# A change to a kernel

A Trainium2 kernel in raw Bass. Each change is traced through the code before it is run; then its result is given, and at the end why.

## The inputs

From the reference program:

~~~python
D_MODEL = 1024
BATCH = 1
SEQ = 256
DEPTH = 1
CHUNK = 64
N_ATTN_HEADS = 8
HEAD_DIM = 64
ATTN_WIDTH = N_ATTN_HEADS * HEAD_DIM
CONV_GROUPS = 8
CONV_WIDTH_CH = 512
CONV_K = 3
Q_BLOCK = 128
FFN_HIDDEN = int(math.ceil(8 * D_MODEL / 3 / 256) * 256)
RMS_EPS = 1e-6
_COLS = [ATTN_WIDTH, ATTN_WIDTH, ATTN_WIDTH, N_ATTN_HEADS,
         CONV_WIDTH_CH, CONV_WIDTH_CH, CONV_WIDTH_CH,
         D_MODEL, D_MODEL]
IN_COLS = sum(_COLS)
_SPLITS = list(np.cumsum(_COLS)[:-1])
MEM_LEN = 256
RET_HEADS = 4
RET_HEAD_DIM = 128
RET_WIDTH = RET_HEADS * RET_HEAD_DIM
DIFF_HEADS = 4
DIFF_HALF_DIM = 64
DIFF_V_DIM = 2 * DIFF_HALF_DIM
DIFF_WIDTH = DIFF_HEADS * DIFF_V_DIM
MIX_WIDTH = RET_WIDTH + DIFF_WIDTH
IN_COLS_2 = 4 * RET_WIDTH + 3 * DIFF_WIDTH
MEM_HEADS = 4
MEM_HEAD_DIM = D_MODEL // MEM_HEADS
D_FF = 2816
CHUNK_2 = 128
EPS = 1e-6
NEG_BIG = -1e30
_drawn_inputs = setup_inputs
def setup_inputs(seed=0):
    out = dict(first_inputs(seed))
    for name, value in second_inputs(seed + 1).items():
        if name != "x":
            out[name + "_2"] = value
    return out
def setup_inputs(seed=0):
    import zlib
    import numpy as np
    out = dict(_drawn_inputs(seed))
    spreads = {}
    factors = {'norm_ffn1_2': 8.0,
     'norm_mix_2': 4.164,
     'ret_norm_2': 8.0,
     'diff_q_norm_2': 8.0,
     'diff_k_norm_2': 8.0,
     'diff_norm_2': 64.0,
     'norm_mem_q_2': 8.0,
     'norm_mem_kv_2': 8.0,
     'mem_q_norm_2': 8.0,
     'mem_k_norm_2': 8.0,
     'norm_ffn2_2': 26.08,
     'norm_out_2': 8.384}
    for name, (base, spread) in spreads.items():
        noise = np.random.default_rng([zlib.crc32(name.encode()), seed]).standard_normal(out[name].shape)
        drawn = base * np.exp(spread * noise) if base else spread * noise
        out[name] = __import__('jax').numpy.asarray(drawn.astype(out[name].dtype))
    for name, factor in factors.items():
        out[name] = (out[name] * factor).astype(out[name].dtype)
    return out
~~~

## The kernel

This version passes the check below. Parts that the changes do not touch are left out, as marked.

~~~python
from contextlib import ExitStack
import concourse.bass as bass
from concourse import mybir
F32 = mybir.dt.float32
F32R = mybir.dt.float32r
ALU = mybir.AluOpType
ACT = mybir.ActivationFunctionType
AX = mybir.AxisListType.X
P = 128
T = 256
D = 1024
KD = D // P
# ... lines 13 to 18 left out
Q, K, V, GB, GC, HC, GATE_C, GATE_A = 0, 2, 4, 6, 8, 10, 12, 16
BR0, BR1, OUT1, MEMK = 20, 22, 24, 28
FFN = [32, 67, 128]
MEMV = [65, 100]
DQ, DK, DV, RQ, RK, RV, RG = 102, 104, 106, 108, 110, 112, 114
OUT2, MEMQ, OUTM = 116, 120, 124
# ... lines 25 to 31 stand in the diff
    for i, c in enumerate(chunks):
        b = (first + i) % 2
        BEFORE[c] = next((x for x in reversed(BANK) if BANK[x] == b), None)
        BANK[c] = b
        FREED[c] = sum((x in BY_ACT) == (c in BY_ACT) for x in BANK)
through_banks(range(Q, BR0))
through_banks(range(MEMK, MEMK + 4))
through_banks(range(MEMV[0], MEMV[0] + 2))
through_banks(range(MEMV[1], MEMV[1] + 2))
through_banks(range(DQ, RG + 2))
through_banks(range(MEMQ, MEMQ + 4))
for f in range(2):
    AFTER_FFN[MEMV[f]] = AFTER_FFN[MEMV[f] + 1] = f
S_FFN0, S_FFN1, S_MIX2, S_MEMQ, S_FFN2, S_OUT = range(6)
LAST = [OUT1 + 4, FFN[0] + FFN_CHUNKS, FFN[1] + FFN_CHUNKS, OUT2 + 4, OUTM + 4, FFN[2] + FFN_CHUNKS]
N_X0, N_MEM, N_POST0, N_FFN0, N_POST1, N_FFN1, N_MIX2, N_MEMQ, N_FFN2, N_OUT = range(10)
# ... lines 48 to 54 left out
G_FFN1, G_MIX2, G_MEMQ, G_MEMKV, G_FFN2 = 32, 40, 48, 56, 64
CONV, RETN, DIFN, MQN, MKN, DQN, DKN, LAMQ, LAMK, BF = 80, 92, 93, 94, 96, 98, 99, 100, 101, 102
C_ID, C_ONE, C_HALVES, C_TRI, C_CAUSAL, C_END = 0, 128, 256, 384, 640, 896
def build(nc, a, out):
    with ExitStack() as ctx:
        def sb(name, shape, dt=F32):
            return ctx.enter_context(nc.sbuf_tensor(name, shape, dt))
        def sem(name):
            return ctx.enter_context(nc.semaphore(name))
# ... lines 64 to 66 left out
        x_n = sb("x_n", [P, 2, D])
        act_both = sb("act_both", [P, KD, 2, T], F32R)
        act_hi, act_lo = act_both[:, :, 0, :], act_both[:, :, 1, :]
# ... lines 70 to 89 left out
        const = sb("const", [P, C_END])
        table = sb("table", [P, 8, T])
        par_rows = sb("par_rows", [P, P])
        par = sb("par", [P, P])
        first_rows = sb("first_rows", [KD, P])
        first_gain = sb("first_gain", [P, KD])
        wf = sb("wf", [P, KD, 8])
# ... lines 97 to 102 left out
        idle = L0[:, 0, :]
# ... lines 104 to 119 left out
        sel = table[:, 0:4, :].rearrange("p a b -> p (a b)").rearrange("p (h m) -> p h m", h=8)
# ... lines 121 to 123 left out
        wf_hi4, wf_lo4 = (w.rearrange("p k (g n) -> p k g n", g=4)[:, :, :, 0:8] for w in (wf_hi, wf_lo))
        wf4 = wf[:, :, None, :].to_broadcast([P, KD, 4, 8])
        alibi, decay = table[:, 0:4, :], table[:, 4:8, :]
        k_sq = [gate[:, 4 + 2 * t:6 + 2 * t, :].rearrange("p a b -> p (a b)") for t in range(2)]
        k_n = [gate[:, 2 * t:2 * t + 2, :].rearrange("p a b -> p (a b)") for t in range(2)]
# ... lines 129 to 138 left out
        ident = const[:, C_ID:C_ID + P]
# ... lines 140 to 157 left out
        up_banks, gate_banks = (ctx.enter_context(nc.psum_tensor(n, [P, 2, 512], F32)) for n in ("up_banks", "gate_banks"))
        bank = [x[:, i, :] for x in (up_banks, gate_banks) for i in range(2)]
        bank += [ctx.enter_context(nc.psum_tensor(f"bank{i}", [P, 512], F32))[:, :] for i in range(4, 8)]
        pair = [b.rearrange("p (a t) -> p a t", a=2) for b in bank]
        quad = [b.rearrange("p (a t) -> p a t", a=4) for b in bank]
        UP, SUM, AUX, ACC = 0, 2, 3, 4
        gate_halves, up_halves = (x[:, :, :].rearrange("p m (s t) -> p m t s", s=2) for x in (gate_banks, up_banks))
        SCORES, TURN, VALUES = (ACC, ACC + 1, UP, UP + 1), (ACC + 2, SUM, SUM, UP), (ACC + 3, AUX, AUX, UP + 1)
        DIFF_OUT, RET_OUT = (ACC + 3, SUM), (SUM, AUX)
        x_landed, const_landed, par_landed = sem("x_landed"), sem("const_landed"), sem("par_landed")
        ident_landed = sem("ident_landed")
        gain_landed, gain_turned, gain_done = sem("gain_landed"), sem("gain_turned"), sem("gain_done")
        wf_landed, mem_landed, table_landed = sem("wf_landed"), sem("mem_landed"), sem("table_landed")
        landed = [sem(f"landed{i}") for i in range(RING)]
        half_landed, half_hi_done, half_lo_done = sem("half_landed"), sem("half_hi_done"), sem("half_lo_done")
        idle_ready = sem("idle_ready")
        hi_done, lo_done, used = sem("hi_done"), sem("lo_done"), sem("used")
        tokens_done = sem("tokens_done")
        up_free, up_free_act = sem("up_free"), sem("up_free_act")
# ... lines 177 to 180 left out
        kscaled_done, k_turned, k_done = sem("kscaled_done"), sem("k_turned"), sem("k_done")
        zeroed, par_turned, par_ready = sem("zeroed"), sem("par_turned"), sem("par_ready")
        x_turned, x_done = sem("x_turned"), sem("x_done")
# ... lines 184 to 190 stand in the diff
        rn_done, rt_done, rhi_done, rlo_done = sem("rn_done"), sem("rt_done"), sem("rhi_done"), sem("rlo_done")
        wf_hi_done, wf_lo_done = sem("wf_hi_done"), sem("wf_lo_done")
        fz_done, fexp_done, fln_done = sem("fz_done"), sem("fexp_done"), sem("fln_done")
# ... lines 194 to 211 left out
        w_in, w_in2 = a["w_in"][0], a["w_in_2"][0]
        def wait_read(engine, c):
            engine.wait_ge(up_free_act if c in BY_ACT else up_free, FREED[c])
        def token_result(engine, c, t):
            if t == 0:
                engine.wait_ge(tokens_done, TOKEN_PAIRS.index(c) + 1)
            else:
                engine.wait_ge(used, c + 2)
            return bank[UP + BANK[c + t]]
# ... lines 221 to 226 left out
        def of_x(x, q):
            return x[:, q % 2, 512 * (q // 2):512 * (q // 2) + 512]
        def parameters(engine):
            engine.wait_ge(zeroed, 1)
            def rows(r, n, src, cols=P, at=0):
                engine.dma_start(par_rows[r:r + n, at:at + cols], src).then_inc(par_landed, 16)
# ... lines 233 to 248 left out
        def store(engine, t, j):
            cols = slice(512 * j, 512 * j + 512)
            engine.dma_start(out[0, P * t:P * t + P, cols], m_n[:, t, cols]).then_inc(stored, 16)
        @block.sync
        def _(sp):
            def slot(c):
                return c % RING
            def free(c):
                if isinstance(c, int) and c < RING:
                    return
                sp.wait_ge(lo_done, c - RING + 1)
# ... lines 260 to 269 left out
            def wholes(c, w, col, n):
                for i in range(n):
                    whole(c + i, w, col + 256 * i, slot(c + i))
            def norm_rows(name):
                sp.dma_start(gain_rows[:, :], a[name][0:1, :].to_broadcast([P, D])).then_inc(rows_landed, 16)
# ... lines 275 to 277 left out
            def feed_forward(base, w_g, g_col, w_u, u_col, w_d):
                whole(base, w_g, g_col, slot(base))
                whole(base + 1, w_u, u_col, slot(base + 1))
                with sp.Fori(0, PAIRS - 2) as t:
# ... lines 282 to 284 left out
                    whole(c + 2, w_u, t * 256 + (u_col + 256), slot(base + 4))
                last = base + FFN_CHUNKS - 1
                whole(last - 3, w_g, (PAIRS - 1) * 256 + g_col, slot(last - 3))
# ... lines 288 to 303 stand in the diff
            sp.wait_ge(pv_done, 4)
            norm_rows("norm_mix_post")
            for j in range(4):
                rows(OUT1 + j, a["w_out"][0], 256 * j, 2, 0, D, slot(OUT1 + j))
            token_pair(MEMK, a["mem_w_kv_2"][0], 0)
            token_pair(MEMK + 2, a["mem_w_kv_2"][0], 512)
            sp.wait_ge(m_gained, 4)
            norm_rows("norm_ffn_post")
            feed_forward(FFN[0], a["w_gate_up"][0], 0, a["w_gate_up"][0], HID, a["w_down"][0])
            token_pair(MEMV[0], a["mem_w_kv_2"][0], D)
            feed_forward(FFN[1], a["ffn1_w1_2"][0], 0, a["ffn1_w3_2"][0], 0, a["ffn1_w2_2"][0])
            token_pair(MEMV[1], a["mem_w_kv_2"][0], D + 512)
            for c, col in ((DQ, 2048), (DK, 2560), (DV, 3072), (RQ, 0), (RK, 512), (RV, 1024), (RG, 1536)):
# ... lines 317 to 325 left out
            sp.wait_ge(m_gained, 8)
            sp.wait_ge(pv_done, 6)
            norm_rows("norm_out_2")
            feed_forward(FFN[2], a["ffn2_w1_2"][0], 0, a["ffn2_w3_2"][0], 0, a["ffn2_w2_2"][0])
            for t, j in ((1, 0), (0, 0), (1, 1)):
                sp.wait_ge(nat_done[t], j + 1)
                store(sp, t, j)
            sp.wait_ge(stored, 64)
        @block.tensor
        def _(pe):
            def three(dst, w, lo_w, x, lo_x, first, last, group=True):
                pe.matmul(dst, w, x, start=first, stop=False, skip_group_check=not group)
                pe.matmul(dst, w, lo_x, start=False, stop=False, skip_group_check=not group)
                return pe.matmul(dst, lo_w, x, start=False, stop=last, skip_group_check=not group)
# ... lines 340 to 342 left out
            def up_bank_free(c):
                if c in AFTER_FFN:
                    pe.wait_ge(up_read, PAIRS * AFTER_FFN[c] + PAIRS)
                elif BEFORE[c] is not None:
                    wait_read(pe, BEFORE[c])
            def up_product(dst, place, hi, lo, ready=None, base=0, halves=False, between=None):
                wh = w_hi[:, place, :].rearrange("p (k n) -> p k n", k=KD)
# ... lines 350 to 355 stand in the diff
                else:
                    for k in range(KD):
                        if between is not None and k == 2:
                            between()
# ... lines 360 to 366 left out
            def up(c, hi, lo, ready=None, base=0, between=None):
                up_bank(c)
                up_product(pair[UP + BANK[c]], c % RING, hi, lo, ready, base, between=between)
            def up_tok(c, hi, lo, half, ready=None):
                cc = c + half
                pe.wait_ge(lo_done, cc + 1)
                wh = w_hi[:, cc % RING, :].rearrange("p (k n) -> p k n", k=4)
                wl = w_lo[:, cc % RING, :].rearrange("p (k n) -> p k n", k=4)
                for t in range(2):
                    if half == 0:
                        up_bank_free(c + t)
                    xs = slice(t * P, t * P + P)
                    for k in range(4):
                        kk = 4 * half + k
                        if ready is not None and t == 0:
                            pe.wait_ge(ready, kk + 1)
                        mm = three(bank[UP + BANK[c + t]], hi[:, kk, xs], lo[:, kk, xs], wh[:, k, :], wl[:, k, :],
                                   kk == 0, kk == KD - 1)
                    if half and t == 0:
                        mm.then_inc(tokens_done, 1)
                mm.then_inc(used, 1)
            def tokens(c, hi, lo, ready=None):
                up_tok(c, hi, lo, 0, ready)
                up_tok(c, hi, lo, 1, ready)
            def factor_rows(i, to):
                pe.wait_ge(diag_done, i + 1)
                for t in range(2):
                    mm = pe.matmul(bank[to][:, t * P:t * P + P], ones, diag[:, t, :], start=True, stop=True)
                mm.then_inc(rows_done, 1)
            def turn_x(n, h):
                for p in (2 * h, 2 * h + 1):
                    for t in range(2):
                        pe.wait_ge(x_done, 4 * n + 2 * h + max(t, p % 2) + 1)
                        for m in range(2):
                            d0 = (2 * p + m) * P
                            mm = pe.transpose(pair[ACC + p][:, m, t * P:t * P + P], x_n[:, t, d0:d0 + P], ident)
                    mm.then_inc(x_turned, 1)
# ... lines 404 to 474 left out
            def feed_forward(f, prep, norm, banks_before, extra=None, between=None):
# ... lines 476 to 501 left out
                last = base + FFN_CHUNKS - 1
                pe.wait_ge(lo_done, last - 2)
                pe.wait_ge(gate_read, n + PAIRS - 1)
                halves_product(gate_banks, (last - 3) % RING)
                pe.wait_ge(lo_done, last - 1)
                pe.wait_ge(up_read, n + PAIRS - 1)
                halves_product(up_banks, (last - 2) % RING)
                ffn_chunk(last - 1, f, PAIRS - 2, "", (last - 1) % RING)
                ffn_chunk(last, f, PAIRS - 1, "last", last % RING)
                pe.wait_ge(gate_read, n + PAIRS)
            pe.wait_ge(idle_ready, 1)
            for _ in range(10):
                pe.matmul(bank[AUX][:, 0:P], idle, idle, start=True, stop=True)
# ... lines 515 to 535 stand in the diff
            up(K, act_hi, act_lo)
            pe.wait_ge(par_ready, 2)
            pe.matmul(bank[SUM][:, 0:2], ones, lam_p, start=True, stop=True).then_inc(lam_done, 1)
            up(K + 1, act_hi, act_lo)
            pe.wait_ge(wf_lo_done, 1)
            aux(A_F)
            for k in range(KD):
                mm = three(bank[AUX][:, 0:T], wf_hi[:, k, :], wf_lo[:, k, :], act_hi[:, k, :], act_lo[:, k, :],
                           k == 0, k == KD - 1)
            mm.then_inc(aux_done, 1)
            tokens(V, act_hi, act_lo)
            up(GB, act_hi, act_lo)
            up(GB + 1, act_hi, act_lo)
# ... lines 549 to 619 left out
            for b in range(4):
                for m in range(2):
                    for t in range(2):
                        d0 = (2 * b + m) * P
# ... lines 624 to 636 left out
            def turn_keys():
                for h in range(4):
                    pe.wait_ge(kscaled_done, h + 1)
                    for i in range(2):
                        for t in range(2):
                            n0 = (2 * h + i) * P
                            mm = pe.transpose(pair[ACC + h][:, i, t * P:t * P + P], raw_k[:, t, n0:n0 + P], ident)
                    mm.then_inc(k_turned, 1)
            feed_forward(0, 2, N_FFN0, (MEMK + 2, MEMK + 3), turn_keys)
            up_tok(MEMV[0], mix_hi, mix_lo, 0)
            turn_x(S_FFN1, 0)
            turn_x(S_FFN1, 1)
            up_tok(MEMV[0], mix_hi, mix_lo, 1)
            feed_forward(1, 3, N_FFN1, (MEMV[0], MEMV[0] + 1))
            up_tok(MEMV[1], mix_hi, mix_lo, 0)
            turn_x(S_MIX2, 0)
            turn_x(S_MIX2, 1)
            up_tok(MEMV[1], mix_hi, mix_lo, 1)
# ... lines 655 to 661 stand in the diff
                for t in range(2):
                    o = 8 * t + 2 * b
# ... lines 664 to 672 stand in the diff
                mm.then_inc(aux_done, 1)
            up_tok(DV, act_hi, act_lo, 0)
            turn_diff_keys(0)
            up_tok(DV, act_hi, act_lo, 1)
            turn_diff_keys(1)
            wait_read(pe, DQ + 1)
# ... lines 679 to 681 left out
            up(RQ, act_hi, act_lo)
# ... lines 683 to 723 left out
            wait_read(pe, RV + 1)
# ... lines 725 to 734 left out
            def out2(j):
                s = slice((4 + 2 * j) % KD, (4 + 2 * j) % KD + 2)
                down(OUT2 + j, mix_hi[:, s, :], mix_lo[:, s, :], j == 0, acc_done if j == 3 else None,
                     between=turn_first if j == 3 else None)
# ... lines 739 to 766 left out
            def mem_scores(h):
                wait_read(pe, MEMQ + h)
# ... lines 769 to 781 left out
            def mem_values(h):
# ... lines 783 to 787 left out
                for e in range(2):
                    for k in range(2):
                        d0 = (2 * h + e) * P
# ... lines 791 to 793 left out
            def mem_output(h):
                pe.wait_ge(mixlo_done, 8 + 2 * h + 2)
                s = slice(2 * h, 2 * h + 2)
                down(OUTM + h, mix_hi[:, s, :], mix_lo[:, s, :], h == 0, acc_done if h == 3 else None,
                     between=(lambda: turn_x(S_FFN2, 0)) if h == 3 else None)
# ... lines 799 to 824 left out
        def _(act):
            copy, table_exp = ACT.Copy, ACT.Exp
            def hi(c):
                place = c % RING
                act.wait_ge(landed[place], 16 * (c // RING + 1))
                if c >= RING:
                    act.wait_ge(used, c - RING + 1)
                act.activation(w_hi[:, place, :], stage[:, place, :], copy).then_inc(hi_done, 1)
            def hi_in_loop(t, first):
# ... lines 834 to 836 left out
                act.activation(w_hi[:, place, :], stage[:, place, :], copy).then_inc(hi_done, 1)
            def gained(gains, col, turned, after, blocks=range(KD)):
                for b in blocks:
                    act.wait_ge(x_turned, 4 * turned + b // 2 + 1)
                    if b == 0 and after:
                        act.wait_ge(used, after)
                    act.activation(act_hi[:, b, :], pair[ACC + b // 2][:, b % 2, :], copy,
                                   scale=gains[:, col + b:col + b + 1]).then_inc(act_hi_done, 1)
            def warm(function):
                act.activation(small[:, 6:7], eps, function)
            def square(n, q, src):
                if 4 * n + q >= 3:
                    act.wait_ge(ssq_done, 4 * n + q - 2)
                act.activation(scratch[(4 * n + q) % 3], src, ACT.Square, accum_out=square_sums[n][:, q:q + 1]
                               ).then_inc(ssq_done, 1)
            def squares(n, s, quarters=range(4)):
                for q in quarters:
                    act.wait_ge(x_done, 4 * s + q + 1)
                    square(n, q, of_x(x_n, q))
# ... lines 856 to 858 left out
            def deviation(n):
                act.wait_ge(ms_done, n + 1)
                act.activation(deviations[n], mean_sq[n], ACT.Sqrt, bias=eps, scale=1.0 / D).then_inc(std_done, 1)
            def rows_out(n, of):
                act.wait_ge(rows_done, ROWS.index(n) + 1)
                act.activation(rs[:, :], bank[of][:, 0:T], copy).then_inc(rs_done, 1)
# ... lines 865 to 867 left out
            def scaled_tok(c, t, to, r):
                act.activation(to, token_result(act, c, t), copy, scale=r[:, t:t + 1]).then_inc(up_free_act, 1)
# ... lines 870 to 876 left out
            def feed_forward(f):
# ... lines 878 to 881 left out
                def hidden_hi(t, i, after, to):
                    act.wait_ge(h_done, t + (f * PAIRS + i + 1))
                    if after is not None:
                        act.wait_ge(used, after)
                    act.activation(to, h_T, copy).then_inc(ffn_hi_done, 1)
                hidden(0, 0)
                hidden_hi(0, 0, None if f == 0 else FFN[f - 1] + FFN_CHUNKS, ffn_hi[:, :, :])
                with act.Fori(0, PAIRS - 2) as t:
                    hi_in_loop(t, base + 4)
                    hidden(t, 1)
                    hi_in_loop(t, base + 5)
                    hi_in_loop(t, base + 6)
# ... lines 894 to 938 stand in the diff
            hi(5)
            hi(6)
            hi(7)
            act.wait_ge(r_done, N_X0 + 1)
            scaled_tok(V, 0, v_tok[:, 0, :], factors[N_X0])
# ... lines 944 to 948 left out
            scaled_tok(V, 1, v_tok[:, 1, :], factors[N_X0])
            act.wait_ge(table_landed, 64)
            act.activation(sel_r, sel, copy)
# ... lines 952 to 955 left out
            act.activation(negc, bank[AUX][:, T:2 * T], copy, scale=-1.0).then_inc(negc_done, 1)
# ... lines 957 to 962 left out
            def conv_hi(b):
# ... lines 964 to 966 left out
                act.activation(mix_hi[:, b, :], y_T[:, b % 2, :], copy).then_inc(mixhi_done, 1)
            def keep_probs(e, to):
                act.wait_ge(tp_done, e + 1)
                act.activation(to, quad[ACC + (e if e < 6 else e - 6) % 4], copy).then_inc(tp_free, 1)
# ... lines 971 to 986 left out
            act.dma_start(table[:, :, :], a["consts"][:, C_END + 1024:C_END + 3072].rearrange("p (h m) -> p h m", h=8)
                          ).then_inc(table_landed, 16)
            hi(19)
            hi(20)
            for b in range(4):
                act.wait_ge(pv_done, b + 1)
                act.activation(mix_hi[:, 4 + b, :], pair[ACC + b][:, 0, :], copy).then_inc(mixhi_done, 1)
# ... lines 994 to 1002 left out
            for i in range(4):
# ... lines 1004 to 1006 left out
                act.activation(act_hi[:, 2 * i:2 * i + 2, :], gate_c[:, 2 * i:2 * i + 2, :], copy).then_inc(act_hi_done, 2)
            hi(26)
            def key_read(p, t):
                src = token_result(act, MEMK + 2 * p, t)
                if p:
                    wait_read(act, MEMK + t)
# ... lines 1013 to 1016 left out
                act.activation(raw_k[:, t, 512 * p:512 * p + 512], src, copy).then_inc(up_free_act, 1)
            for b in range(KD):
# ... lines 1019 to 1021 left out
                act.activation(mix_hi[:, b, :], pair[b // 2][:, b % 2, :], copy,
                               scale=par[:, G_MEMKV + b:G_MEMKV + b + 1]).then_inc(mem_hi_done, 1)
# ... lines 1024 to 1044 left out
            wait_read(act, MEMK + 3)
# ... lines 1046 to 1067 left out
            rows_out(N_FFN1, ACC)
            hi(70)
            feed_forward(1)
            warm(ACT.Sqrt)
            squares(N_MIX2, S_MIX2)
            gained(par, G_MIX2, 3, FFN[1] + FFN_CHUNKS - 2)
# ... lines 1074 to 1076 left out
            deviation(N_MIX2)
            hi(103)
            hi(104)
            def diff_query(j):
# ... lines 1081 to 1088 stand in the diff
                s = diffk_f[:, 8 * t:8 * t + 8]
                act.activation(s, s, ACT.Sqrt, bias=diffk_eps[:, t:t + 1], scale=1.0 / 64).then_inc(kd_done, 1)
            def diff_keys(t):
                act.wait_ge(aux_done, A_DK[t] + 1)
                act.activation(k_T[:, :, t * P:t * P + P], quad[AUX], copy, scale=par[:, DKN:DKN + 1]).then_inc(aux_free, 1)
            diff_query(0)
            rows_out(N_MIX2, SUM)
# ... lines 1096 to 1112 stand in the diff
            hi(109)
            diff_keys(1)
            scaled_tok(DV, 1, v_tok[:, 1, :], factors[N_MIX2])
            hi(110)
# ... lines 1117 to 1124 left out
            warm(ACT.Sqrt)
# ... lines 1126 to 1131 left out
            def head_deviations(t, to, summed, done):
                act.wait_ge(summed, t + 1)
                s = to[:, 4 * t:4 * t + 4]
                act.activation(s, s, ACT.Sqrt, bias=eps, scale=1.0 / P).then_inc(done, 1)
# ... lines 1136 to 1142 left out
            def diff_hi(t):
                act.wait_ge(dt_done, t + 1)
                if t == 0:
                    act.wait_ge(used, MEMV[1] + 2)
                act.activation(mix_hi[:, 4:8, t * P:t * P + P], quad[AUX], copy, scale=par[:, DIFN:DIFN + 1]).then_inc(dhi_done, 1)
# ... lines 1148 to 1170 left out
            for t in range(2):
                act.wait_ge(y_done, 4 + t + 1)
                act.activation(mix_hi[:, 0:4, t * P:t * P + P], rg_s[:, :, t * P:t * P + P], copy).then_inc(rhi_done, 1)
# ... lines 1174 to 1178 left out
            def query(h):
                src = result(MEMQ + h)
                if h == 2:
                    act.wait_ge(aux_done, A_QMEM[0] + 1)
                act.activation(q_sq[h % 2][:, :, :], src, ACT.Square).then_inc(qsq_done, 1)
                for i in range(2):
                    e = act.activation(mem_T[:, 2 * h + i, :], src[:, i, :], copy, scale=par[:, MQN + i:MQN + i + 1])
                e.then_inc(up_free_act, 1)
# ... lines 1187 to 1200 left out
            def mem_out(h):
                act.wait_ge(tp_done, 9 + h + 1)
                act.activation(p_memT[:, h % 2, :, :], pair[TURN[h]], copy).then_inc(tp_free, 1)
            def mem_hi(h):
# ... lines 1205 to 1207 left out
                act.activation(mix_hi[:, 2 * h:2 * h + 2, :], pair[VALUES[h]], copy).then_inc(mixhi_done, 2)
# ... lines 1209 to 1222 left out
            mem_out(1)
            query_deviation(1)
            mem_hi(0)
# ... lines 1226 to 1231 stand in the diff
            hi(127)
            mem_hi(2)
# ... lines 1234 to 1242 stand in the diff
            rows_out(N_FFN2, ACC)
            hi(131)
            feed_forward(2)
            warm(ACT.Sqrt)
            squares(N_OUT, S_OUT)
            deviation(N_OUT)
            act.wait_ge(r_done, N_OUT + 1)
            act.wait_ge(m_gained, 12)
            for j in range(2):
                y = m_n[:, 0, 512 * j:512 * j + 512]
                act.activation(y, y, copy, scale=factors[N_OUT][:, 0:1]).then_inc(nat_done[0], 1)
# ... lines 1254 to 1256 left out
        def _(dve):
# ... lines 1258 to 1264 left out
            def lo(c):
                place = c % RING
                dve.wait_ge(hi_done, c + 1)
                dve.tensor_tensor(w_lo[:, place, :], stage[:, place, :], w_hi[:, place, :].bitcast(F32),
                                  ALU.subtract).then_inc(lo_done, 1)
            def lo_in_loop(t, first):
                place = first % RING
                dve.wait_ge(hi_done, t * 3 + (first + 1))
                dve.tensor_tensor(w_lo[:, place, :], stage[:, place, :], w_hi[:, place, :].bitcast(F32),
                                  ALU.subtract).then_inc(lo_done, 1)
            def gained(gains, col, prep, blocks=range(KD)):
                for b in blocks:
                    dve.wait_ge(act_hi_done, 8 * prep + b // 2 * 2 + 2)
                    dve.scalar_tensor_tensor(act_lo[:, b, :], pair[ACC + b // 2][:, b % 2, :], gains[:, col + b:col + b + 1],
                                             act_hi[:, b, :].bitcast(F32), ALU.mult, ALU.subtract
                                             ).then_inc(act_lo_done, 1)
# ... lines 1281 to 1294 left out
            def residual(s, q, scale=None):
                src, x = quarter(dve, s, q), of_x(x_n, q)
                if scale is None:
                    dve.tensor_tensor(x, src, x, ALU.add).then_inc(x_done, 1)
                else:
                    dve.scalar_tensor_tensor(x, src, scale, x, ALU.mult, ALU.add).then_inc(x_done, 1)
            def after_norm(n, s, rows):
                dve.wait_ge(rows_landed, 16 * rows)
                for q in range(4):
                    dve.wait_ge(ssq_done, 4 * n + q + 1)
                    gains = gain_rows[:, 512 * (q // 2):512 * (q // 2) + 512]
                    dve.tensor_tensor(of_x(m_n, q), quarter(dve, s, q), gains, ALU.mult).then_inc(m_gained, 1)
# ... lines 1307 to 1309 left out
                for q in range(4):
                    x, t = of_x(x_n, q), q % 2
                    dve.scalar_tensor_tensor(x, of_x(m_n, q), factors[n][:, t:t + 1], x, ALU.mult, ALU.add).then_inc(x_done, 1)
# ... lines 1313 to 1315 left out
            def scaled(c, to, r):
                dve.tensor_tensor(to, result(c), over(r), ALU.mult).then_inc(up_free, 1)
# ... lines 1318 to 1326 left out
            def read_scores(g, first):
# ... lines 1328 to 1331 left out
                for i in range(2):
                    m = 2 * b + i
                    src = pair[ACC + b - b % 2 + i][:, b % 2, 0:nk]
# ... lines 1335 to 1345 left out
            def feed_forward(f, extra=None):
# ... lines 1347 to 1358 left out
                def up_part(t, i, chunk, to=ffn_lo[:, :, :], of=ffn_hi[:, :, :]):
# ... lines 1360 to 1366 left out
                    dve.tensor_tensor(to, h_T, of.bitcast(F32), ALU.subtract).then_inc(ffn_lo_done, 1)
# ... lines 1368 to 1379 left out
                last = base + FFN_CHUNKS - 1
                lo(last - 1)
                gate_part(PAIRS - 2, 1)
                lo(last)
                silu_part(PAIRS - 2, 1)
                up_part(PAIRS - 2, 1, base + 3, last_lo[:, :, :], last_hi[:, :, :])
                if last + 1 < CHUNKS:
                    lo(last + 1)
                    lo(last + 2)
            dve.memset(idle, 0.0).then_inc(idle_ready, 1)
            dve.wait_ge(gain_turned, 1)
            dve.tensor_copy(first_gain[:, :], bank[SUM][:, 0:KD]).then_inc(gain_done, 1)
            def half_lo(half, ready, done):
# ... lines 1393 to 1417 stand in the diff
            dve.tensor_tensor(lam_p[0:64, 0:1], par[0:64, LAMQ:LAMQ + 1], par[0:64, LAMK:LAMK + 1], ALU.mult)
            dve.tensor_tensor(lam_p[64:P, 1:2], par[64:P, LAMQ:LAMQ + 1], par[64:P, LAMK:LAMK + 1], ALU.mult
                              ).then_inc(par_ready, 1)
            lo(4)
            scaled(K, k_T[:, 0:2, :], rs)
            lo(5)
            dve.wait_ge(lamx_done, 1)
            then(dve.tensor_tensor(lam, lam_e[:, 1:2], lam_e[:, 0:1], ALU.subtract))
            then(dve.tensor_scalar(lam, lam, -LAM_INIT, None, ALU.add))
            then(dve.tensor_scalar(par[:, DIFN:DIFN + 1], par[:, DIFN:DIFN + 1], 1.0 - LAM_INIT, None, ALU.mult))
            scaled(K + 1, k_T[:, 2:4, :], rs)
            lo(6)
            dve.wait_ge(aux_done, A_F + 1)
            dve.tensor_tensor(fz, bank[AUX][:, 0:T], rs[:, :], ALU.mult).then_inc(aux_free, 1)
# ... lines 1432 to 1437 left out
            dve.scalar_tensor_tensor(logf, fz, 0.0, fe, ALU.min, ALU.subtract).then_inc(logf_done, 1)
# ... lines 1439 to 1443 left out
            dve.tensor_copy(logf_tok[:, :, :].rearrange("p t q -> p (t q)"), bank[AUX][:, 0:2 * P]).then_inc(aux_free, 1)
# ... lines 1445 to 1509 left out
            for b in range(4):
                dve.wait_ge(mixhi_done, 4 + b + 1)
                dve.tensor_tensor(mix_lo[:, 4 + b, :], pair[ACC + b][:, 0, :], mix_hi[:, 4 + b, :].bitcast(F32),
                                  ALU.subtract).then_inc(mixlo_done, 1)
# ... lines 1514 to 1524 left out
            for j in range(2):
                dve.wait_ge(gates_done, 4 + 2 * j + 2)
                for i in range(2):
# ... lines 1528 to 1533 left out
                    dve.tensor_tensor(g, pair[ACC + 2 * j + i], g, ALU.mult).then_inc(br_free, 1)
# ... lines 1535 to 1543 left out
            for b in range(KD):
                dve.wait_ge(mem_hi_done, b // 2 * 2 + 2)
                dve.scalar_tensor_tensor(mix_lo[:, b, :], pair[b // 2][:, b % 2, :], par[:, G_MEMKV + b:G_MEMKV + b + 1],
                                         mix_hi[:, b, :].bitcast(F32), ALU.mult, ALU.subtract).then_inc(mem_lo_done, 1)
# ... lines 1548 to 1597 left out
            dve.scalar_tensor_tensor(diff_eps, std, 64 * EPS, std, ALU.mult, ALU.mult).then_inc(teps_done, 1)
            lo(105)
            lo(106)
            def groups(x):
                return x.rearrange("p (g d) -> p g d", g=8)
            def diff_key_sums(t):
                dve.wait_ge(ksq_done, t + 1)
                dve.tensor_reduce(diffk_f[:, 8 * t:8 * t + 8], groups(k_sq[t]), AX, ALU.add).then_inc(ksum_done, 1)
            def diff_key_normal(t):
# ... lines 1607 to 1621 stand in the diff
            dve.wait_ge(diff_f_done, 1)
            for g in range(4):
                read_scores(g, 8)
            softmax_max(2, L0, P)
            lo(110)
            dve.wait_ge(rs_done, 4)
            scaled(RQ, rq_T[:, 0:2, :], rs)
# ... lines 1629 to 1635 stand in the diff
                dve.tensor_scalar(odd, odd, lam, None, ALU.mult)
                first = L[:, 0:8:2, 0:nk]
                then(dve.tensor_tensor(first, first, prec[:, o:o + 8:2, None].to_broadcast([P, 4, nk]), ALU.mult))
                for h in range(4):
                    ins = dve.scalar_tensor_tensor(L[:, 2 * h, 0:nk], L[:, 2 * h + 1, 0:nk], prec[:, o + 2 * h + 1:o + 2 * h + 2],
# ... lines 1641 to 1646 stand in the diff
            scaled(RK, rk_T[:, 0:2, :], rs)
            lo(113)
            scaled(RK + 1, rk_T[:, 2:4, :], rs)
            for t in range(2):
# ... lines 1651 to 1653 left out
                dve.tensor_tensor(diff_n[:, t, :].rearrange("p (h e) -> p h e", h=4), quad[DIFF_OUT[t]],
                                  f[:, :, None].to_broadcast([P, 4, P]), ALU.mult).then_inc(dn_done, 1)
            lo(114)
            def diff_lo(t):
                dve.wait_ge(dhi_done, t + 1)
                s = slice(t * P, t * P + P)
                dve.scalar_tensor_tensor(mix_lo[:, 4:8, s], quad[AUX], par[:, DIFN:DIFN + 1], mix_hi[:, 4:8, s].bitcast(F32),
                                         ALU.mult, ALU.subtract).then_inc(dlo_done, 1)
# ... lines 1662 to 1665 left out
            dve.tensor_tensor(a_T1, quad[ACC + 2], decay[:, :, 0:P], ALU.mult).then_inc(at_done, 1)
# ... lines 1667 to 1687 left out
            for t in range(2):
                dve.wait_ge(rt_done, t + 1)
                g = rg_s[:, :, t * P:t * P + P]
                dve.scalar_tensor_tensor(g, quad[UP + t], par[:, RETN:RETN + 1], g, ALU.mult, ALU.mult).then_inc(y_done, 1)
            for t in range(2):
                dve.wait_ge(rhi_done, t + 1)
                s = slice(t * P, t * P + P)
                dve.tensor_tensor(mix_lo[:, 0:4, s], rg_s[:, :, s], mix_hi[:, 0:4, s].bitcast(F32), ALU.subtract).then_inc(rlo_done, 1)
# ... lines 1696 to 1747 left out
            lo(128)
            for q in range(3):
                residual(S_FFN2, q)
# ... lines 1751 to 1760 stand in the diff
            feed_forward(2)
            dve.wait_ge(rows_landed, 48)
            for q in range(4):
# ... lines 1764 to 1766 left out
                dve.tensor_tensor(of_x(m_n, q), of_x(x_n, q), gains, ALU.mult).then_inc(m_gained, 1)
# ... lines 1768 to 1774 left out
        def _(pool):
# ... lines 1776 to 1780 left out
            pool.memset(par_rows[:, :], 0.0).then_inc(zeroed, 1)
            pool.memset(small[:, :], 0.0).then_inc(zeroed, 1)
            pool.memset(wf_hi.bitcast(F32), 0.0).then_inc(zeroed, 1)
            pool.memset(wf_lo.bitcast(F32), 0.0).then_inc(zeroed, 1)
            pool.memset(z_T[:, :, 0:2], 0.0).then_inc(zeroed, 1)
            pool.memset(eps_t[:, :], EPS).then_inc(zeroed, 1)
# ... lines 1787 to 1791 left out
            for h in range(4):
                wait_read(pool, MEMK + h - h % 2 + 1)
# ... lines 1794 to 1797 left out
def constants():
# ... lines 1799 to 1803 left out
    sel = (i[:, None, None] == np.arange(8)[None, :, None]) * np.ones((1, 1, P))
# ... lines 1805 to 1826 left out
~~~

## The check

Each version is built for the chip and then run in the instruction-level simulator with its race detector on. The run must end, and the outputs must be finite and agree with the reference within bounds. A version can fail by a data race, a semaphore race, a deadlock, NaN or inf, wrong values, a read of memory that it has not written, or a refusal by the build. The simulator fills memory that was never written with NaN and refuses most reads of bytes that still belong to an earlier tile. The race detector takes semaphore waits and drains, with what follows from them, as order. Queue order serves between TensorE's matmuls and transposes, except in the row-tile case below; on another engine it does not order a compute instruction's write after an earlier compute instruction's read, whatever the distance. It also counts as data races, when nothing orders them, two engines on one PSUM bank and 32-partition quadrant, reads included; two matmuls from different row tiles of one tiling mode into one bank and quadrant; and two Pool instructions in which different Q7 cores both read or both write the same 16 partitions, the cores being counted from each operand's start partition. A wait on an engine's compute instruction covers its earlier compute instructions. Most reads of SBUF or PSUM bytes last written under another tensor's name are refused, padding included.

## Change 1, to the kernel above

~~~diff
--- before.py
+++ after.py
@@ -25,7 +25,7 @@
 CHUNKS = 161
 FFN_CHUNKS = 3 * PAIRS
 BANK, BEFORE, FREED, AFTER_FFN = {}, {}, {}, {}
-BY_ACT = {V, V + 1, *range(MEMK, MEMK + 4), MEMV[0], MEMV[0] + 1, MEMV[1], MEMV[1] + 1, DQ, DQ + 1, RV, RV + 1,
+BY_ACT = {V, V + 1, *range(MEMK, MEMK + 4), MEMV[0], MEMV[0] + 1, MEMV[1], MEMV[1] + 1, DQ, DQ + 1, DK, DK + 1, RV, RV + 1,
           DV, DV + 1, *range(MEMQ, MEMQ + 4)}
 TOKEN_PAIRS = [V, MEMK, MEMK + 2, MEMV[0], MEMV[1], DK, DV, RV]
 def through_banks(chunks, first=0):
@@ -184,7 +184,7 @@
         act_hi_done, act_lo_done = sem("act_hi_done"), sem("act_lo_done")
         aux_done, aux_free = sem("aux_done"), sem("aux_free")
         teps_done, dqsq_done, diff_f_done = sem("teps_done"), sem("dqsq_done"), sem("diff_f_done")
-        ksq_done, ksum_done, kd_done = sem("ksq_done"), sem("ksum_done"), sem("kd_done")
+        ksq_done, ksum_done, kd_done, kn_done = sem("ksq_done"), sem("ksum_done"), sem("kd_done"), sem("kn_done")
         dsum_done, dd_done, dn_done = sem("dsum_done"), sem("dd_done"), sem("dn_done")
         dt_done, dhi_done, dlo_done = sem("dt_done"), sem("dhi_done"), sem("dlo_done")
         rsum_done, rmean_done, rsq_done, rd_done = sem("rsum_done"), sem("rmean_done"), sem("rsq_done"), sem("rd_done")
@@ -288,16 +288,23 @@
                 whole(last - 2, w_u, (PAIRS - 1) * 256 + u_col, slot(last - 2))
                 for i in range(2):
                     rows(last - 1 + i, w_d, (PAIRS - 2 + i) * 256, 2, 0, D, slot(last - 1 + i))
-            for t in range(2):
-                sp.dma_start(x_n[:, t, :], a["x"][0, t * P:t * P + P, :]).then_inc(x_landed, 16)
             for half, done in enumerate((half_landed, landed[0])):
+                cols = slice(512 * half, 512 * half + 512)
+                for t in range(2):
+                    sp.dma_start(x_n[:, t, cols], a["x"][0, t * P:t * P + P, cols]).then_inc(x_landed, 16)
                 sp.dma_start(stage[:, 0, half * CH // 2:(half + 1) * CH // 2].rearrange("p (k n) -> p k n", k=KD // 2),
                              w_in.rearrange("(k p) n -> p k n", p=P)[:, half * KD // 2:(half + 1) * KD // 2, 0:2 * P]
                              ).then_inc(done, 16)
-            wholes(Q + 1, w_in, 256, 2)
+            wholes(Q + 1, w_in, 256, 1)
+            sp.dma_start(const[:, P:C_END], a["consts"][:, P:C_END]).then_inc(const_landed, 16)
+            wholes(K, w_in, 256 * 2, 1)
+            sp.dma_start(wf[:, :, :], w_in.rearrange("(k p) n -> p k n", p=P)[:, :, 1536:1544]).then_inc(wf_landed, 16)
             parameters(sp)
             wholes(K + 1, w_in, 256 * 3, 1)
             token_pair(V, w_in, 1024)
+            for r in range(0, P, 32):
+                sp.dma_start(sel[r:r + 32, :, :], a["consts"][0:32, C_END:C_END + 1024].rearrange("p (h m) -> p h m", h=8)
+                             ).then_inc(table_landed, 16)
             wholes(GB, w_in, 1544, 14)
             for i in range(4):
                 rows(BR0 + i, a["w_branch"][0, i // 2], 0, 4, 512 * (i % 2), 512, slot(BR0 + i))
@@ -350,6 +357,8 @@
                 wl = w_lo[:, place, :].rearrange("p (k n) -> p k n", k=KD)
                 if ready is None:
                     for m in range(2):
+                        if between is not None and m:
+                            between()
                         for k in range(KD):
                             mm = three(dst[:, m, :], wh[:, k, m * P:m * P + P], wl[:, k, m * P:m * P + P],
                                        hi[:, k, :], lo[:, k, :], k == 0, k == KD - 1)
@@ -515,21 +524,23 @@
             pe.wait_ge(ident_landed, 16)
             pe.wait_ge(gain_landed, 16)
             pe.transpose(bank[SUM][:, 0:KD], first_rows[:, :], ident[0:KD, 0:KD]).then_inc(gain_turned, 1)
-            pe.wait_ge(x_landed, 32)
-            for b in range(4):
-                for m in range(2):
-                    for t in range(2):
-                        d0 = (2 * b + m) * P
-                        mm = pe.transpose(pair[ACC + b][:, m, t * P:t * P + P], x_n[:, t, d0:d0 + P], ident)
-                mm.then_inc(x_turned, 1)
-            for _ in range(12):
-                pe.matmul(bank[AUX][:, 0:P], idle, idle, start=True, stop=True)
+            for half in range(2):
+                pe.wait_ge(x_landed, 32 * half + 32)
+                for b in (2 * half, 2 * half + 1):
+                    for m in range(2):
+                        for t in range(2):
+                            d0 = (2 * b + m) * P
+                            mm = pe.transpose(pair[ACC + b][:, m, t * P:t * P + P], x_n[:, t, d0:d0 + P], ident)
+                    mm.then_inc(x_turned, 1)
+                for _ in range(6 + 8 * half):
+                    pe.matmul(bank[AUX][:, 0:P], idle, idle, start=True, stop=True)
+            def first_factors():
+                pe.wait_ge(const_landed, 16)
+                factor_rows(0, SUM)
             pe.wait_ge(half_lo_done, 1)
             up_product(pair[UP], 0, act_hi, act_lo, act_lo_done, 0, halves=True)
-            pe.wait_ge(const_landed, 16)
             pe.wait_ge(gain_done, 1)
-            factor_rows(0, SUM)
-            up(Q + 1, act_hi, act_lo)
+            up(Q + 1, act_hi, act_lo, between=first_factors)
             pe.wait_ge(par_landed, 16 * 24)
             pe.wait_ge(rs_done, 1)
             pe.transpose(bank[SUM][:, 0:P], par_rows[:, :], ident).then_inc(par_turned, 1)
@@ -655,7 +666,7 @@
             up(DQ, act_hi, act_lo, act_lo_done, 32)
             factor_rows(ROWS.index(N_MIX2), SUM)
             up(DQ + 1, act_hi, act_lo)
-            up_tok(DK, act_hi, act_lo, 0)
+            tokens(DK, act_hi, act_lo)
             pe.wait_ge(dqsq_done, 2)
             aux(A_DQ)
             for b in range(4):
@@ -664,9 +675,8 @@
                     mm = pe.matmul(bank[AUX][:, o:o + 2], q_sq[b // 2][:, b % 2, t * P:t * P + P], halves[:, 0:P:64],
                                    start=True, stop=True)
             mm.then_inc(aux_done, 1)
-            up_tok(DK, act_hi, act_lo, 1)
             def turn_diff_keys(t):
-                wait_read(pe, DK + t)
+                pe.wait_ge(kn_done, t + 1)
                 aux(A_DK[t])
                 for h in range(4):
                     mm = pe.transpose(quad[AUX][:, h, :], k_n[t][:, h * P:h * P + P], ident)
@@ -894,45 +904,35 @@
                     hidden_hi(t, 1, t * 3 + (base + 4), ffn_hi[:, :, :])
                 last = base + FFN_CHUNKS - 1
                 hi(last - 1)
+                hi(last)
                 hidden(PAIRS - 2, 1)
-                hi(last)
                 hidden_hi(PAIRS - 2, 1, None, last_hi[:, :, :])
                 if last + 1 < CHUNKS:
                     hi(last + 1)
                     hi(last + 2)
             act.dma_start(ident, a["consts"][:, C_ID:C_ID + P]).then_inc(ident_landed, 16)
             act.dma_start(first_rows[:, :], a["norm_mix_pre"][0].rearrange("(k p) -> k p", p=P)).then_inc(gain_landed, 16)
-            act.dma_start(const[:, P:C_END], a["consts"][:, P:C_END]).then_inc(const_landed, 16)
-            act.dma_start(wf[:, :, :], a["w_in"][0].rearrange("(k p) n -> p k n", p=P)[:, :, 1536:1544]
-                          ).then_inc(wf_landed, 16)
-            for r in range(0, P, 32):
-                act.dma_start(sel[r:r + 32, :, :], a["consts"][0:32, C_END:C_END + 1024].rearrange("p (h m) -> p h m", h=8)
-                              ).then_inc(table_landed, 16)
             act.wait_ge(idle_ready, 1)
             act.activation(diag[:, 0, 0:1], idle[:, 0:1], copy)
-            act.wait_ge(x_landed, 32)
-            for q in range(2):
-                square(N_X0, q, of_x(x_n, q))
             first, second = slice(0, CH // 2), slice(CH // 2, CH)
             act.wait_ge(gain_done, 1)
-            gained(first_gain, 0, 0, 0, range(0, 2))
+            gained(first_gain, 0, 0, 0, range(0, 4))
             act.wait_ge(half_landed, 16)
             act.activation(w_hi[:, 0, first], stage[:, 0, first], copy).then_inc(half_hi_done, 1)
-            gained(first_gain, 0, 0, 0, range(2, 4))
+            gained(first_gain, 0, 0, 0, range(4, KD))
             act.wait_ge(landed[0], 16)
             act.activation(w_hi[:, 0, second], stage[:, 0, second], copy).then_inc(hi_done, 1)
-            gained(first_gain, 0, 0, 0, range(4, KD))
-            for q in range(2, 4):
+            warm(ACT.Sqrt)
+            hi(1)
+            for q in range(4):
                 square(N_X0, q, of_x(x_n, q))
-            hi(1)
+            act.wait_ge(zeroed, 6)
+            deviation(N_X0)
+            hi(2)
+            rows_out(N_X0, SUM)
+            hi(3)
             act.wait_ge(wf_landed, 16)
-            act.wait_ge(zeroed, 6)
             act.activation(wf_hi4, wf4, copy).then_inc(wf_hi_done, 1)
-            warm(ACT.Sqrt)
-            deviation(N_X0)
-            rows_out(N_X0, SUM)
-            hi(2)
-            hi(3)
             hi(4)
             act.wait_ge(lam_done, 1)
             act.activation(lam_e, bank[SUM][:, 0:2], table_exp).then_inc(lamx_done, 1)
@@ -1081,8 +1081,10 @@
                 src = result(DQ + j)
                 act.activation(q_sq[j][:, :, :], src, ACT.Square).then_inc(dqsq_done, 1)
                 act.activation(q_T[:, 2 * j:2 * j + 2, :], src, copy, scale=par[:, DQN:DQN + 1]).then_inc(up_free_act, 1)
-            def diff_key_squares(t):
-                act.activation(k_sq[t], token_result(act, DK, t), ACT.Square).then_inc(ksq_done, 1)
+            def diff_key_in(t):
+                src = token_result(act, DK, t)
+                act.activation(k_sq[t], src, ACT.Square).then_inc(ksq_done, 1)
+                act.activation(k_n[t], src, copy).then_inc(up_free_act, 1)
             def diff_key_deviation(t):
                 act.wait_ge(teps_done, 1)
                 act.wait_ge(ksum_done, t + 1)
@@ -1096,17 +1098,16 @@
             hi(105)
             diff_query(1)
             hi(106)
+            hi(107)
+            diff_key_in(0)
+            diff_key_in(1)
+            diff_key_deviation(0)
+            diff_key_deviation(1)
             act.wait_ge(aux_done, A_DQ + 1)
-            act.wait_ge(teps_done, 1)
             for t in range(2):
                 s = slice(8 * t, 8 * t + 8)
                 e = act.activation(diff_f[:, s], bank[AUX][:, s], ACT.Sqrt, bias=diff_eps[:, t:t + 1])
             e.then_inc(aux_free, 1)
-            diff_key_squares(0)
-            hi(107)
-            diff_key_deviation(0)
-            diff_key_squares(1)
-            diff_key_deviation(1)
             hi(108)
             diff_keys(0)
             scaled_tok(DV, 0, v_tok[:, 0, :], factors[N_MIX2])
@@ -1226,6 +1227,7 @@
             mem_hi(1)
             mem_exps(2)
             mem_exps(3)
+            warm(ACT.Sqrt)
             hi(126)
             mem_out(2)
             mem_out(3)
@@ -1234,9 +1236,10 @@
             mem_hi(3)
             hi(128)
             hi(129)
-            gained(par, G_FFN2, 5, MEMQ + 4)
-            warm(ACT.Sqrt)
-            squares(N_FFN2, S_FFN2)
+            gained(par, G_FFN2, 5, MEMQ + 4, range(0, 4))
+            squares(N_FFN2, S_FFN2, range(0, 2))
+            gained(par, G_FFN2, 5, 0, range(4, KD))
+            squares(N_FFN2, S_FFN2, range(2, 4))
             deviation(N_FFN2)
             hi(130)
             warm(ACT.Silu)
@@ -1393,25 +1396,26 @@
                 dve.wait_ge(ready, 1)
                 dve.tensor_tensor(w_lo[:, 0, half], stage[:, 0, half], w_hi[:, 0, half].bitcast(F32), ALU.subtract
                                   ).then_inc(done, 1)
+            gained(first_gain, 0, 0, range(0, 4))
             half_lo(slice(0, CH // 2), half_hi_done, half_lo_done)
-            gained(first_gain, 0, 0, range(0, 4))
+            gained(first_gain, 0, 0, range(4, KD))
             half_lo(slice(CH // 2, CH), hi_done, lo_done)
-            gained(first_gain, 0, 0, range(4, KD))
             lo(1)
-            dve.wait_ge(wf_hi_done, 1)
-            dve.wait_ge(zeroed, 6)
-            dve.tensor_tensor(wf_lo4, wf4, wf_hi4.bitcast(F32), ALU.subtract).then_inc(wf_lo_done, 1)
             mean_square(N_X0)
             inverse(N_X0)
+            dve.wait_ge(ident_landed, 16)
             spread(N_X0)
+            lo(2)
             dve.wait_ge(rs_done, 1)
             def query(c):
                 src, b = result(c), 2 * (c - Q)
                 dve.scalar_tensor_tensor(q_T[:, b:b + 2, :], src, 0.125, over(rs), ALU.mult, ALU.mult).then_inc(up_free, 1)
             query(Q)
-            lo(2)
+            dve.wait_ge(zeroed, 6)
             lo(3)
             query(Q + 1)
+            dve.wait_ge(wf_hi_done, 1)
+            dve.tensor_tensor(wf_lo4, wf4, wf_hi4.bitcast(F32), ALU.subtract).then_inc(wf_lo_done, 1)
             dve.wait_ge(par_turned, 1)
             dve.tensor_copy(par[:, :], bank[SUM][:, 0:P]).then_inc(par_ready, 1)
             dve.wait_ge(par_ready, 1)
@@ -1607,15 +1611,16 @@
                 dve.wait_ge(kd_done, t + 1)
                 f = diffk_f[:, 8 * t:8 * t + 8]
                 then(dve.reciprocal(f, f))
-                dve.tensor_tensor(groups(k_n[t]), groups(token_result(dve, DK, t)), f[:, :, None].to_broadcast([P, 8, 64]),
-                                  ALU.mult).then_inc(up_free, 1)
+                wait_read(dve, DK + t)
+                dve.tensor_tensor(groups(k_n[t]), groups(k_n[t]), f[:, :, None].to_broadcast([P, 8, 64]),
+                                  ALU.mult).then_inc(kn_done, 1)
+            lo(107)
+            diff_key_sums(0)
+            diff_key_sums(1)
+            diff_key_normal(0)
+            diff_key_normal(1)
             dve.wait_ge(aux_free, A_DQ + 1)
             dve.reciprocal(diff_f, diff_f).then_inc(diff_f_done, 1)
-            diff_key_sums(0)
-            lo(107)
-            diff_key_normal(0)
-            diff_key_sums(1)
-            diff_key_normal(1)
             lo(108)
             lo(109)
             dve.wait_ge(table_landed, 80)
@@ -1629,7 +1634,6 @@
             for g in range(4, 8):
                 read_scores(g, 8)
             softmax_max(3, L1, T)
-            lo(111)
             def difference(tile, L, nk):
                 o = inverse_sums(tile)
                 odd = prec[:, o + 1:o + 8:2]
@@ -1641,6 +1645,7 @@
                                                    L[:, 2 * h, 0:nk], ALU.mult, ALU.add)
                 ins.then_inc(p_done, 1)
             difference(2, L0, P)
+            lo(111)
             difference(3, L1, T)
             scaled(RQ + 1, rq_T[:, 2:4, :], rs)
             lo(112)
@@ -1751,10 +1756,10 @@
             gained(par, G_FFN2, 6, range(0, 2))
             residual(S_FFN2, 3)
             gained(par, G_FFN2, 6, range(2, KD))
-            lo(129)
             mean_square(N_FFN2)
             inverse(N_FFN2)
             spread(N_FFN2)
+            lo(129)
             lo(130)
             gate_sum(FFN[2] + 1)
             lo(131)
~~~

### Trace

1. Hunks in order.
- BY_ACT gains DK, DK+1, so FREED and `wait_read` move to `up_free_act`.
- New semaphore kn_done.
- SP: x loads go by column halves, 4 DMAs on x_landed. The const, wf and sel loads move from ACT to SP.
- `up_product`: `between` is called at m=1 when ready is None.
- PE start: x transposes in halves with waits 32 and 64; 6 and 14 filler matmuls on AUX; `factor_rows(0, SUM)` inside Q+1.
- PE: `tokens(DK)` is whole; `turn_diff_keys` waits kn_done.
- ACT feed_forward: hi(last) comes before hidden.
- ACT start: the x_landed wait is dropped; warm, squares, deviation, hi and wf are reordered.
- ACT: `diff_key_in` squares and copies into k_n; the A_DQ sqrt is later.
- ACT tail: `warm(ACT.Sqrt)` is earlier; `gained` and `squares` are interleaved.
- DVE start: gained, lo, wf_lo and the zeroed wait are reordered; an ident_landed wait is new.
- DVE: k_n is scaled in place; diff_f's reciprocal, lo(111) and lo(129) move.

2. BY_ACT. `FREED[c] = sum((x in BY_ACT) == (c in BY_ACT) for x in BANK)` recounts for every later chunk. DK's old read was DVE `.then_inc(up_free, 1)`; the new one is ACT `copy).then_inc(up_free_act, 1)` in `diff_key_in(t)`. That is one increment per chunk on the other semaphore, so membership and increments agree. ACT order is DQ, DQ+1, DK, DK+1, DV, which is chunk order.

3. k_n in place. ACT's copy writes k_n[t]. DVE waits kd_done, then `wait_read(dve, DK + t)` on up_free_act, then multiplies k_n[t] in place and increments kn_done. PE's `pe.wait_ge(kn_done, t + 1)` follows both. The squares go to gate rows 4 to 7 and k_n to rows 0 to 3, so they are disjoint. Whether an earlier reader of gate rows 0 to 3 is covered for ACT's new write is partly in left-out lines. ACT itself has waited x_done of S_MIX2 and `used` at FFN[1]'s end, after DVE's feed-forward work.

4. DK and dqsq: could a cycle form? PE's `tokens(DK)` needs DQ and DQ+1 read by `diff_query(0)` and `(1)`, and lo(107) for its second half. ACT issues hi(107) before `diff_key_in(0)`. DVE does lo(107) before `diff_key_sums(0)`. PE then does A_DQ, and ACT's wait on it stands after both key deviations, which need only DVE's key sums. DVE waits `aux_free, A_DQ + 1` last. No cycle closes.

5. x_landed. SP issues x half 0 (t=0,1), a stage half, x half 1 (t=0,1) and the other stage half, with no wait between. Each x DMA adds 16 to x_landed, 64 in total. PE's first trip waits `32 * half + 32` = 32. With all four in flight, their per-engine increments can mix. The Trainium skill's page DMA: Bandwidth & Descriptors says completion is not FIFO per issuing engine, and that two in-flight DMAs sharing a semaphore can satisfy an intermediate count early. So 32 can be reached partly by half 1 while half 0 is still landing. This is a real hazard. Whether the detector treats one queue's increments as ordered is unknown. The second wait, 64, is the full count and is sound.

6. ACT's dropped x_landed wait. `square` now reads x_n after `gained(first_gain, 0, 0, 0, range(4, KD))`, whose b=6 waits x_turned 4. PE incremented that after waiting x_landed 64, so all of x_n is covered. The fourth square waits ssq_done 1 for its scratch slot.

7. ACT start, line by line. The waits in order are idle_ready 1, gain_done 1, x_turned up to 4, half_landed 16 and landed[0] 16. Then comes `warm(ACT.Sqrt)`, which is `act.activation(small[:, 6:7], eps, function)`, then hi(1), four squares, and only then `act.wait_ge(zeroed, 6)`. In the old order that wait stood before `warm(ACT.Sqrt)`.
Who writes those bytes? Pool: `pool.memset(small[:, :], 0.0).then_inc(zeroed, 1)`, the second increment, and `pool.memset(eps_t[:, :], EPS).then_inc(zeroed, 1)`, the sixth. The warm writes column 6 of small, which the Pool memset also writes.
Is the memset ordered by another route?
- idle_ready comes from DVE's `dve.memset(idle, 0.0)`.
- gain_done goes DVE, PE gain_turned, ident_landed and gain_landed, which are ACT's own DMAs with no wait before them.
- x_turned goes through PE to x_landed, SP DMAs issued before `parameters(sp)`.
- half_landed and landed[0] are also issued before `parameters`, where `engine.wait_ge(zeroed, 1)` stands. That wait would cover only par_rows, not small.

None of the printed waits reaches Pool's second memset. ACT's write to small[:, 6:7] is therefore unordered with Pool's write. The definition of eps is left out; if it lies in eps_t, its read is unordered with the sixth memset as well.

8. Does timing rescue it? Pool probably finishes early in practice, so NaN is unlikely, but the detector takes order only from waits and drains. The later wait at `deviation(N_X0)` comes after the warm and does not order it.

9. Rest of the start. DVE: after lo(1), `mean_square` needs ssq from ACT, which needs hi(1) and the squares only. `spread` feeds diag_done, and PE takes it in the middle of Q+1 after const_landed. rows_done releases ACT's `rows_out`, after hi(2). DVE's lo(2) needs only hi(2). There is no cycle. SUM holds gain_turned's result until `gain_done`, which PE waits on before Q+1. `wf_hi4` is written after zeroed 6, and DVE waits zeroed 6 before touching wf_lo4 and lam_p. The diag priming write by ACT precedes `spread` through ssq_done.

10. sel and table. The sel loads are now issued by SP. ACT waits table_landed 64 before issuing the table DMA, so 80 stays unambiguous.

11. Tail and feed-forward. `gained` for blocks 0 to 3, then `squares` 0 and 1, then blocks 4 to 7: DVE's residuals 0 to 2 precede its `gained`, so x_done is available. The earlier hi(last) in feed_forward needs only landed and used of its slot's previous chunk, which PE reaches before the last pair's up product. lo(111) after `difference(2, ...)` delays weights only; PE's need for the p_done products does not depend on 111 in the printed lines.

12. Weighing. Two faults stand. The x_landed wait at 32 is met by mixed increments, if the detector does not treat the queue as ordered. The warm before the zeroed wait leaves ACT and Pool both writing small with nothing ordering them, on every schedule. The second is the more certain, so the forecast is a data race on small (and probably eps_t), with a semaphore race on x_landed as the alternative.

Verdict before the run: it fails with a data race (chance of passing: 7 in 100).

### Result

The version failed with a semaphore race.

~~~text
SemaphoreRace: PE (I-373) waits for semaphore $100 x_landed >= 32, which can be met by SP (I-52) (incremented it to 16), SP (I-53) (incremented it to 32) and also by SP (I-55) (incremented it to 48), SP (I-56) (incremented it to 64): on hardware the wait may pass after either.
~~~

## Trying a fix

Step 5 found it: PE's `x_landed >= 32` can be met by SP's I-55 and I-56 as well as I-52 and I-53. Each half needs its own semaphore. Step 7's warm before `zeroed` 6 is mended too, with ACT's existing wait moved up.

~~~diff
--- before.py
+++ after.py
@@ -166,4 +166,5 @@
         DIFF_OUT, RET_OUT = (ACC + 3, SUM), (SUM, AUX)
         x_landed, const_landed, par_landed = sem("x_landed"), sem("const_landed"), sem("par_landed")
+        x_half_landed = sem("x_half_landed")
         ident_landed = sem("ident_landed")
         gain_landed, gain_turned, gain_done = sem("gain_landed"), sem("gain_turned"), sem("gain_done")
@@ -292,5 +293,6 @@
                 cols = slice(512 * half, 512 * half + 512)
                 for t in range(2):
-                    sp.dma_start(x_n[:, t, cols], a["x"][0, t * P:t * P + P, cols]).then_inc(x_landed, 16)
+                    sp.dma_start(x_n[:, t, cols], a["x"][0, t * P:t * P + P, cols]
+                                 ).then_inc(x_landed if half else x_half_landed, 16)
                 sp.dma_start(stage[:, 0, half * CH // 2:(half + 1) * CH // 2].rearrange("p (k n) -> p k n", k=KD // 2),
                              w_in.rearrange("(k p) n -> p k n", p=P)[:, half * KD // 2:(half + 1) * KD // 2, 0:2 * P]
@@ -526,5 +528,5 @@
             pe.transpose(bank[SUM][:, 0:KD], first_rows[:, :], ident[0:KD, 0:KD]).then_inc(gain_turned, 1)
             for half in range(2):
-                pe.wait_ge(x_landed, 32 * half + 32)
+                pe.wait_ge(x_landed if half else x_half_landed, 32)
                 for b in (2 * half, 2 * half + 1):
                     for m in range(2):
@@ -923,9 +925,9 @@
             act.wait_ge(landed[0], 16)
             act.activation(w_hi[:, 0, second], stage[:, 0, second], copy).then_inc(hi_done, 1)
+            act.wait_ge(zeroed, 6)
             warm(ACT.Sqrt)
             hi(1)
             for q in range(4):
                 square(N_X0, q, of_x(x_n, q))
-            act.wait_ge(zeroed, 6)
             deviation(N_X0)
             hi(2)
~~~

Each half's two DMAs add exactly 32 to their own semaphore, so both PE waits are for a full count. ACT passes `zeroed` 6 before the warm and the squares, and DVE's `mean_square` follows through `ssq_done`. One more semaphore is used, a small risk. A left-out wait on `x_landed`, or a left-out user of the gate rows that ACT's copy into `k_n` now writes, is the larger risk. Chance of passing: 77 in 100.

The patched version passed the check.

The run confirms that both findings are gone together; the patched version was not run on a chip. Moving `act.wait_ge(zeroed, 6)` above the warm was not tested alone, so that hunk is not proven. The patch cures the race and keeps the loads in halves; ACT's `hi(1)` and first squares now also wait for Pool's memsets. That `mean_square` follows through `ssq_done` is likely but rests on left-out lines.

## Why change 1 failed

By the message, and by the Trainium skill's page DMA: Bandwidth & Descriptors, a wait below the total of the DMAs in flight on one semaphore can be met by the wrong ones.

The chip is at risk too: PE could transpose x_n columns still landing. No chip run of this kernel is shown.

Before the change, two DMAs gave 32 in all and both PE and ACT waited for 32, so no partial count existed.

The trace in hindsight. Step 5 found the cause, with the right numbers. It went wrong at "Whether the detector treats one queue's increments as ordered is unknown". The check takes waits and drains, with what follows from them, as order, and the printed SP loop has no wait between the halves. The increments of half 1 are ordered neither after PE's wait nor after those of half 0. Step 5 could have been closed as a failure; step 12 then ranked it second as less certain.

Step 7's reading of `warm(ACT.Sqrt)` ahead of `act.wait_ge(zeroed, 6)` holds: no printed wait orders the write of `small[:, 6:7]` after Pool's memset of small. The patched version moves the wait above the warm. No message for this fault was shown, and no run tested it alone.

Step 12 also gave no reason why the race on small would be reported before the one on `x_landed`.

Step 4 has a false detail that does not touch the result. DK is 104, so the second half of `tokens(DK)` waits `lo_done` for 106, which is lo(105); lo(107) belongs to the second half of DV. The key deviations also wait for `teps_done`, which DVE increments before lo(105), so it still holds that no cycle closes there. In step 7's list of waits, `half_landed` stands between x_turned 2 and x_turned 3, not after x_turned 4.

To carry over. When a load is split into DMAs that share one semaphore, check that every wait on it asks for the full total of those that can be in flight; where a wait must ask for a partial count, even on one issuing queue, give those DMAs their own semaphore or have the later DMAs ordered after that wait or after the increments that it counts.
